# A change to a kernel

A Trainium2 kernel in raw Bass. Each change is traced through the code before it is run; then its result is given, and at the end why.

## The inputs

From the reference program:

~~~python
D_MODEL = 1024
BATCH = 1
SEQ = 1024
DEPTH = 1
DEC_BATCH = 8
DEC_SEQ = 8
PAST_LEN = 2048
PAGE_SIZE = 128
HEAD_DIM = 64
MIX_WIDTH = D_MODEL
ATT_HEADS = MIX_WIDTH // (2 * HEAD_DIM)
ATT_KV_HEADS = ATT_HEADS // 4
ATT_GROUP = ATT_HEADS // ATT_KV_HEADS
WINDOW = 128
ATT_BLOCK = WINDOW
ATT_Q = ATT_HEADS * HEAD_DIM
ATT_KV = ATT_KV_HEADS * HEAD_DIM
DN_HEADS = 8
DN_DK = HEAD_DIM
DN_DV = HEAD_DIM
DN_WIDTH = DN_HEADS * DN_DV
DN_QKV = 2 * DN_HEADS * DN_DK + DN_WIDTH
CONV_W = 4
DN_CHUNK = 64
IN_WIDTH = ATT_Q + 2 * ATT_KV + DN_QKV + DN_WIDTH + 2 * DN_HEADS
N_KEYS = 128
N_EXPERTS = N_KEYS * N_KEYS
PEER_HEADS = 8
PEER_QDIM = 256
PEER_TOPK = 16
PEER_BLOCK = 256
PLE_DIM = 256
EPS = 1e-6
kernel_name = 'hymba_swa_gdn_peer_step'
~~~

The reference program's inputs, by name, type and shape:

~~~text
x_prompt: float32 [1, 1024, 1024]
x_sample: float32 [8, 8, 1024]
p_prompt: float32 [1, 1, 1024, 256]
p_sample: float32 [1, 8, 8, 256]
cache_swa_k: float32 [1, 8, 128, 2, 64]
cache_swa_v: float32 [1, 8, 128, 2, 64]
state_conv: float32 [1, 8, 3, 1536]
state_delta: float32 [1, 8, 8, 64, 64]
norm_mix: float32 [1, 1024]
w_in: float32 [1, 1024, 2832]
conv_w: float32 [1, 4, 1536]
attn_sinks: float32 [1, 8]
dn_a_log: float32 [1, 8]
dn_dt_bias: float32 [1, 8]
dn_norm: float32 [1, 64]
w_out: float32 [1, 1024, 1024]
norm_ffn: float32 [1, 1024]
peer_wq: float32 [1, 1024, 2048]
peer_keys1: float32 [1, 8, 128, 128]
peer_keys2: float32 [1, 8, 128, 128]
peer_u: float32 [1, 16384, 1024]
peer_v: float32 [1, 16384, 1024]
norm_ple: float32 [1, 1024]
ple_in: float32 [1, 256, 1024]
ple_gate: float32 [1, 1024, 1024]
norm_final: float32 [1024]
~~~

## The kernel

This version passes the check below. Parts that the changes do not touch are left out, as marked.

~~~python
import concourse.bass as bass
from concourse import mybir
from contextlib import ExitStack
F32 = mybir.dt.float32
I32 = mybir.dt.int32
U32 = mybir.dt.uint32
ALU = mybir.AluOpType
ACT = mybir.ActivationFunctionType
AXX = mybir.AxisListType.X
P = 128
D = 1024
KD = D // P
# ... lines 13 to 20 left out
DH = 8
PAIRS = DH // 2
DQKV = 3 * DH * HD
CB = DQKV // P
# ... lines 25 to 40 left out
def mixer_block(nc, sems, a, out, h_rows):
    with ExitStack() as ctx:
# ... lines 43 to 46 left out
        bank = [ctx.enter_context(nc.psum_tensor(f"mbank{b}", [P, 512], F32)) for b in range(8)]
# ... lines 48 to 76 left out
        cacc = sb("cacc_sb", [P, CB, P])
        cs = sb("cs_sb", [P, CB, P])
        qT = sb("qT_sb", [P, GRP, P])
        kT = sb("kT_sb", [P, 2 * P])
        kv = sb("kv_sb", [P, 2, P])
        v_old = sb("v_old_sb", [P, P])
        zs = sb("zs_sb", [P, 512])
        ab_raw = sb("ab_raw_sb", [P, 2 * DH])
        sc = sb("att_sc", [P, AH, 2 * WIN])
        am = sb("att_m", [P, 6, AH])
        pT = sb("att_pT", [P, AH, 2, P])
        gt = sb("gate_small", [P, 12, DH])
        rn = sb("m_rn", [P, 3, 16])
        rows = sb("dn_rows", [P, 6, 512])
        vb = sb("dn_vb", [P, 512])
        rT = sb("dn_rT", [P, 5, 4, P])
        s2 = sb("dn_s2", [P, PAIRS, P])
        eg = sb("dn_eg", [P, PAIRS])
        qT_s = qT[:, :, :].rearrange("p c t -> p (c t)")[:, 0:DB * GRP * DS].rearrange("p (b h t) -> p b h t", b=DB, h=GRP)
        x_res = rT[:, 0:2, :, :].rearrange("p a c t -> p (a c t)")
        dt_ = cacc[:, 0:DH, :]
        cs_flat = cs[:, :, :].rearrange("p c t -> p (c t)")
        crow = cs_flat
        sq = cs_flat[:, 0:1024]
        y0, y1, ty = (cs_flat[:, n * 512:(n + 1) * 512] for n in range(3))
        rows_flat = rows[:, :, :].rearrange("p c t -> p (c t)")
        lt = rows_flat[:, 0:1024].rearrange("p (h t) -> p h t", h=DH)
        qk = rows_flat[:, 1024:2048].rearrange("p (h t) -> p h t", h=DH)
        vn = rows[:, 4, :]
        stconv = rows_flat[0:24, 0:DQKV]
        pT_flat = pT[:, :, :, :].rearrange("p h c t -> p (h c t)")
        bt = pT_flat[:, 0:1024].rearrange("p (h t) -> p h t", h=DH)
# ... lines 109 to 115 stand in the diff
        at = [0]
        def over(n):
            at[0] += n
            assert at[0] <= KD * INW
            return w_flat[:, at[0] - n:at[0]]
        s2s = over(DB * PAIRS * P).rearrange("p (b c v) -> p b c v", b=DB, c=PAIRS)
        kgm = over(DB * PAIRS * NS).rearrange("p (b c t) -> p b c t", b=DB, c=PAIRS)
        qgm = over(DB * PAIRS * NS).rearrange("p (b c t) -> p b c t", b=DB, c=PAIRS)
        ktm = over(2 * 512).rearrange("p (r n) -> p r n", r=2)
        kc = over(DB * P).rearrange("p (b n) -> p b n", b=DB)
        vc = over(DB * P).rearrange("p (b n) -> p b n", b=DB)
        kcT = over(DB * P).rearrange("p (b n) -> p b n", b=DB)
        vnew = over(DB * P).rearrange("p (b n) -> p b n", b=DB)
        ssc = over(2 * DB * SKEYS).rearrange("p (b k) -> p b k", k=SKEYS)
        sm = over(6 * 2 * DB).rearrange("p (r n) -> p r n", r=6)
        spT = over(512).rearrange("p (b r) -> p b r", b=2 * DB)
        spTn = over(512).rearrange("p (b r) -> p b r", b=2 * DB)
        egb = over(DB * PAIRS).rearrange("p (b c) -> p b c", b=DB)
        gmb = over(DB * DH).rearrange("p (b c) -> p b c", b=DB)
        sink_s = sb("sink_s", [P, 2])
        names = ("const_in w_dn_in w_in_in w_out_in misc_in consts x_in rms xn_ready xT_ps aT_ready dqkv_ps "
                 "cin_ready kv_ps kv_sb q_ps q_sb z_ps z_sb silu_done conv_done rows_ps sq_done ssq_done rn_sqrt "
                 "soft_in soft_out gate_ready gsum_ps e_in exp_ready drow_ready rT_ps rT_a rT_v gram_ps "
                 "kgs_ps y0_ready b_ready t_ps t_sb zz_ps xx_ready y1_ps y1_sb ty_ps ty_sb yz_ps vn_ready "
                 "o_ps upd_ps osq_done ossq orms dn_ready dnT_ps dnT_sb score_ps sc_ready nm_ready "
                 "prob_done probs_ready pT_ps pT_sb att_ps att_sb proj_ps h_ready h_out sp_passed "
                 "state_out stc_in stc_ps stc_sb cache_in state_in vnew_in kcT_ps kcT_sb over_clear "
                 "ktm_ready supd_ps supd_done conv_ps conv_sb crow_out out_done mm_masked sexp sprobs "
# ... lines 144 to 303 left out
        def _(pe):
# ... lines 305 to 331 left out
            def keys_values(i, r):
                for k in range(KD):
                    t.matmul(bank[3][0:r, 384:400], aT[:, k, 0:r], w_in[:, k, C_AB:INW],
                             start=(k == 0), stop=(k == KD - 1))
                for k in range(KD):
                    t.matmul(bank[3][0:r, 0:256], aT[:, k, 0:r], w_in[:, k, C_K:C_DN],
                             start=(k == 0), stop=(k == KD - 1))
                for k in range(KD):
                    m = t.matmul(bank[3][:, 256:256 + r], w_in[:, k, C_K:C_K + P], aT[:, k, 0:r],
                                 start=(k == 0), stop=(k == KD - 1))
                m.then_inc(s["kv_ps"], 1)
            def z_rows(i, r):
                pe.wait_ge(s["cin_ready"], 3 * i + 2)
                for k in range(KD):
                    m = t.matmul(bank[7][0:r, :], aT[:, k, 0:r], w_in[:, k, C_Z:C_AB],
                                 start=(k == 0), stop=(k == KD - 1))
                m.then_inc(s["z_ps"], 1)
            def front(i):
# ... lines 350 to 354 left out
                keys_values(i, P)
                z_rows(i, P)
            def front_sampled(i, r):
# ... lines 358 to 366 left out
                keys_values(i, r)
                pe.wait_ge(s["conv_sb"], 2)
                for c in range(CB):
                    if c == 8:
                        pe.wait_ge(s["cin_ready"], 3 * i + 1)
                    m = t.transpose(bank[6 + c // 4 % 2][:, (c % 4) * P:(c % 4) * P + r], crow[0:r, c * P:(c + 1) * P], ident[0:r, 0:r])
                    if c % 4 == 3:
                        m.then_inc(s["dqkv_ps"], 1)
                z_rows(i, r)
            def out_products(i, r):
                pe.wait_ge(s["dnT_sb"], i + 1)
                for n in range(2):
                    for k in range(KD):
                        m = t.matmul(bank[2 + n][0:r, :], (attT if k < 4 else dnT)[:, k % 4, 0:r], w_out[:, k, n * 512:(n + 1) * 512],
                                     start=(k == 0), stop=(k == KD - 1))
                    m.then_inc(s["proj_ps"], 1)
            def tile(i, r, sampled, ahead, before):
                pe.wait_ge(s["q_sb"], i + 1)
                pe.wait_ge(s["kv_sb"], i + 1)
                if not sampled:
                    for hh in range(AH):
                        g, p = divmod(hh, GRP)
                        m = t.matmul(bank[hh // 2][:, (hh % 2) * 256:(hh % 2) * 256 + 256],
                                     qT[g * HD:(g + 1) * HD, p, :], kT[g * HD:(g + 1) * HD, :], start=True, stop=True)
                    m.then_inc(s["score_ps"], 1)
                else:
                    pe.wait_ge(s["stc_in"], 16)
                    for c in range(CB):
                        m = t.transpose(bank[3][:, c * 24:(c + 1) * 24], stconv[:, c * P:(c + 1) * P], ident[0:24, 0:24])
                    m.then_inc(s["stc_ps"], 1)
                pe.wait_ge(s["silu_done"], i + 1)
                pe.wait_ge(s["soft_in"], i + 1)
                for c in range(CB):
                    m = t.transpose(bank[4 + c // 4][0:r, (c % 4) * P:(c % 4 + 1) * P], cs[:, c, 0:r], ident[:, :])
                m.then_inc(s["rows_ps"], 1)
                pe.wait_ge(s["gate_ready"], i + 1)
                pe.wait_ge(s["z_sb"], i + 1)
                cum = tri8 if sampled else tri
                same = same8 if sampled else ones
                t.matmul(bank[7][0:r, 0:DH], cum[0:r, 0:r], gt[0:r, 5, :], start=True, stop=True)
                t.matmul(bank[7][0:r, DH:2 * DH], same[0:r, 0:r], gt[0:r, 5, :], start=True, stop=True)
                if sampled:
                    pe.wait_ge(s["mm_masked"], 1)
                    m = t.matmul(bank[7][:, 64:128], ones[0:r, :], gmb[0:r, :, :], start=True, stop=True)
                else:
                    m = t.matmul(bank[7][:, 64:64 + DH], ones[0:r, :], gt[0:r, 5, :], start=True, stop=True)
                    pe.wait_ge(s["sc_ready"], i + 1)
                for hh in range(DH):
                    m = t.matmul(bank[hh // 4][0:r, (hh % 4) * P:(hh % 4) * P + r],
                                 gt[0:r, 5, hh:hh + 1].to_broadcast([r, r]), cum[0:r, 0:r], start=True, stop=True)
                m.then_inc(s["gsum_ps"], 1)
                if before:
                    out_products(i - 1, P)
                    pe.wait_ge(s["h_ready"], i)
                if not sampled:
                    pe.wait_ge(s["probs_ready"], i + 1)
                    pe.wait_ge(s["e_in"], i + 1)
                    for hh in range(AH):
                        for b in range(2):
                            m = t.transpose(bank[hh // 2][:, ((hh % 2) * 2 + b) * P:((hh % 2) * 2 + b + 1) * P],
                                            sc[:, hh, b * P:(b + 1) * P], ident[:, :])
                    m.then_inc(s["pT_ps"], 1)
                pe.wait_ge(s["drow_ready"], i + 1)
# ... lines 430 to 469 left out
                for n in range(n_lv):
                    if ahead and n in gaps:
# ... lines 472 to 475 left out
                    for hh in range(DH):
                        rhs = xx[0:r, hh, 0, 0:r] if n else ident[0:r, 0:r]
                        m = t.matmul(bank[hh // 4][0:r, (hh % 4) * P:(hh % 4) * P + r], bt[0:r, hh, 0:r], rhs,
                                     start=True, stop=True)
                    m.then_inc(s["t_ps"], 1)
                    if ahead and n == 1:
                        pe.wait_ge(s["y0_ready"], i + 1)
                        x_T(i + 1, P)
                    if ahead and n in gaps:
                        dqkv(i + 1, P, gaps[n][1])
                    if n:
                        pe.wait_ge(s["t_sb"], (NX - 1) * i + n)
                        for hh in range(DH):
                            b, o = 2 + hh // 2, (hh % 2) * 256
                            t.matmul(bank[b][0:r, o:o + r], xx[0:r, hh, 1, 0:r], t1[0:r, hh, 0:r], start=True, stop=True)
                            m = t.matmul(bank[b][0:r, o + P:o + P + r], t1[0:r, hh, 0:r], xx[0:r, hh, 1, 0:r], start=True, stop=True)
# ... lines 492 to 499 left out
                if ahead:
                    pe.wait_ge(s["cin_ready"], 3 * i + 6)
                heads(6, lambda hh: xx[0:r, hh, 1, 0:r], y0, s["y1_ps"])
                if ahead:
                    queries(i + 1, P, (0,))
                if not sampled:
                    pe.wait_ge(s["b_ready"], NB * i + NB)
                    pe.wait_ge(s["y1_sb"], i + 1)
                    heads(7, lambda hh: bt[0:r, hh, 0:r], y1, s["ty_ps"])
                    if ahead:
                        queries(i + 1, P, (1,))
                    pe.wait_ge(s["ty_sb"], i + 1)
                    heads(6, lambda hh: xx[0:r, hh, 1, 0:r], ty, s["yz_ps"])
                    if ahead:
                        queries(i + 1, P, (2, 3))
                pe.wait_ge(s["vn_ready"], i + 1)
                for c in range(PAIRS):
                    o = bank[0][0:r, c * P:(c + 1) * P]
                    if sampled:
                        for b in range(DB):
                            t.matmul(o, qgm[:, b, c, :], s2s[:, b, c, :], start=(b == 0), stop=False)
                    else:
                        t.matmul(o, rT[:, 4, c, 0:r], s2[:, c, :], start=True, stop=False)
                    for e in range(2):
                        hh = 2 * c + e
                        m = t.matmul(bank[0][0:r, hh * HD:(hh + 1) * HD], qk[0:r, hh, 0:r],
                                     vn[0:r, hh * HD:(hh + 1) * HD], start=False, stop=(e == 1))
                m.then_inc(s["o_ps"], 1)
                if sampled:
                    for b in range(DB):
                        pe.wait_ge(s["ktm_ready"], b + 1)
                        if b >= 2:
                            pe.wait_ge(s["supd_done"], b - 1)
                        for c in range(PAIRS):
                            m = t.matmul(bank[1 + b % 2][:, c * P:(c + 1) * P], ktm[0:r, b % 2, c * P:(c + 1) * P],
                                         vn[0:r, c * P:(c + 1) * P], start=True, stop=True)
                        m.then_inc(s["supd_ps"], 1)
                else:
                    for c in range(PAIRS):
                        m = t.matmul(bank[1][:, c * P:(c + 1) * P], rows[0:r, 5, c * P:(c + 1) * P],
                                     vn[0:r, c * P:(c + 1) * P], start=True, stop=True)
# ... lines 541 to 553 stand in the diff
                    m = t.transpose(bank[1 + b // 4][:, (b % 4) * P:(b % 4 + 1) * P], kc[:, b, :], ident[:, :])
                m.then_inc(s["kcT_ps"], 1)
                pe.wait_ge(s["kcT_sb"], 1)
                for b in range(DB):
                    for g in range(2):
                        o = (b % 3) * SKEYS
                        q = qT[:, :, :].rearrange("p c t -> p (c t)")[g * HD:(g + 1) * HD, b * GRP * DS:(b + 1) * GRP * DS]
                        bk = bank[1 + 3 * g + b // 3]
                        t.matmul(bk[0:GRP * DS, o:o + WIN], q, kcT[g * HD:(g + 1) * HD, b, :], start=True, stop=True)
                        m = t.matmul(bk[0:GRP * DS, o + WIN:o + SKEYS], q,
                                     kT[g * HD:(g + 1) * HD, P + b * DS:P + (b + 1) * DS], start=True, stop=True)
                m.then_inc(s["score_ps"], 1)
                pe.wait_ge(s["sprobs"], 1)
                for n in range(2 * DB):
                    t.transpose(bank[1][:, n * 32:(n + 1) * 32], ssc[0:32, n, 0:WIN], ident[0:32, 0:32])
                    m = t.transpose(bank[2][0:DS, n * 32:(n + 1) * 32], ssc[0:32, n, WIN:SKEYS], ident[0:32, 0:32])
                m.then_inc(s["pT_ps"], 1)
                pe.wait_ge(s["pT_sb"], TILES + 1)
                pe.wait_ge(s["vnew_in"], 16 * DB)
                for b in range(DB):
                    for g in range(2):
                        n = b * 2 + g
                        o = bank[3][g * HD:(g + 1) * HD, n * 32 % 512 - g * 32:n * 32 % 512 - g * 32 + 32]
                        t.matmul(o, vc[:, b, g * HD:(g + 1) * HD], spT[:, n, :], start=True, stop=False)
                        m = t.matmul(o, vnew[0:DS, b, g * HD:(g + 1) * HD], spTn[0:DS, n, :], start=False, stop=True)
                m.then_inc(s["att_ps"], 1)
                pe.wait_ge(s["att_sb"], TILES + 1)
            NB = len(LEVELS)
# ... lines 582 to 600 left out
        def _(act):
            ac = nc.scalar
            row = lambda ap, n: ap.rearrange("(o n) -> o n", o=1).to_broadcast([P, n])
# ... lines 604 to 609 left out
            with nc.allow_non_contiguous_dma(reason="small weights onto the partitions"):
# ... lines 611 to 613 left out
                for hh in range(AH):
                    gg, p = divmod(hh, GRP)
                    act.dma_start(sink_s[p * DS:(p + 1) * DS, gg:gg + 1],
                                   a["attn_sinks"][0:1, hh:hh + 1].to_broadcast([DS, 1])).then_inc(s["const_in"], 16)
            act.wait_ge(s["consts"], 1)
            act.wait_ge(s["const_in"], 16 * (6 + 1 + TAPS + AH))
            ac.activation(neg_a[:, :], neg_a[:, :], ACT.Exp)
            act.drain()
            ac.mul(neg_a[:, :], neg_a[:, :], -1.0)
            def x_rms(i, r):
                act.wait_ge(s["x_in"], 16 * (i + 1))
                ac.activation(aT[0:r, :, :].rearrange("p k t -> p (k t)"), x[0:r, :], ACT.Square, accum_out=st[0:r, 0:1])
                act.drain()
                ac.activation(st[0:r, 1:2], st[0:r, 0:1], ACT.Sqrt, scale=1.0 / D, bias=eps[0:r, :]).then_inc(s["rms"], 1)
            def conv_in(i, r, sampled, b):
                act.wait_ge(s["dqkv_ps"], 3 * i + b + 1)
                if sampled:
                    src = bank[6 + b % 2][:, :].rearrange("p (c t) -> p c t", c=4)[:, :, 0:r].rearrange("p c (q t) -> p c q t", t=DS)
                    for c in range(4):
                        dst = cin[:, b * 4 + c, 0:DB * 11].rearrange("p (q t) -> p q t", t=11)[:, :, 3:11]
                        m = ac.activation(dst, src[:, c], ACT.Copy)
                else:
                    m = ac.activation(cin[:, b * 4:b * 4 + 4, 3:3 + P],
                                      bank[6 + b % 2][:, :].rearrange("p (c t) -> p c t", c=4), ACT.Copy)
                m.then_inc(s["cin_ready"], 1)
            def queries(i, r, sampled):
                act.wait_ge(s["q_ps"], i + 1)
                if sampled:
                    for p in range(GRP):
                        m = ac.activation(qT_s[:, :, p, :], bank[2][:, p * P:p * P + NS].rearrange("p (b t) -> p b t", b=DB), ACT.Copy, scale=HD ** -0.5)
# ... lines 644 to 658 stand in the diff
                    for n, b in enumerate((0, 1, 4)):
                        act.wait_ge(s["conv_ps"], 2 + n)
                        m = ac.activation(crow[0:r, n * 512:(n + 1) * 512], bank[b][0:r, :], ACT.Copy)
                    m.then_inc(s["conv_sb"], 1)
# ... lines 663 to 669 stand in the diff
                    for c in range(CB):
                        m = ac.activation(cin[:, c, 0:DB * 11].rearrange("p (q t) -> p q t", t=11)[:, :, 0:3],
# ... lines 672 to 681 stand in the diff
                act.drain()
                ac.activation(gt[0:r, 2, :], gt[0:r, 2, :], ACT.Ln, bias=one[0:r, :]).then_inc(s["soft_out"], 1)
                act.wait_ge(s["rows_ps"], i + 1)
                for n in range(2):
                    m = ac.activation(sq[0:r, n * 512:(n + 1) * 512], bank[4 + n][0:r, :], ACT.Square)
                m.then_inc(s["sq_done"], 1)
                act.wait_ge(s["ssq_done"], i + 1)
                ac.activation(rn[0:r, 1, :], rn[0:r, 0, :], ACT.Sqrt, bias=eps[0:r, :]).then_inc(s["rn_sqrt"], 1)
                if not sampled:
                    act.wait_ge(s["nm_ready"], i + 1)
                    for hh in range(AH):
                        ac.activation(sc[:, hh, :], sc[:, hh, :], ACT.Exp, bias=am[:, 2, hh:hh + 1], accum_out=am[:, 4, hh:hh + 1])
                    act.drain()
                    ac.activation(am[:, 3, :], am[:, 3, :], ACT.Exp).then_inc(s["prob_done"], 1)
                act.wait_ge(s["e_in"], i + 1)
                ac.activation(gt[0:r, 8, :], gt[0:r, 6, :], ACT.Exp)
                ac.activation(gt[0:r, 9, :], gt[0:r, 7, :], ACT.Exp)
                if sampled:
                    ac.activation(egb[:, :, :], egb[:, :, :], ACT.Exp)
                else:
                    ac.activation(eg[:, :], eg[:, :], ACT.Exp)
                ac.activation(dt_[0:r, :, 0:r], dt_[0:r, :, 0:r], ACT.Exp).then_inc(s["exp_ready"], 1)
                if not sampled:
                    act.wait_ge(s["pT_ps"], i + 1)
                    for b in range(4):
                        m = ac.activation(pT[:, 2 * b:2 * b + 2, :, :], bank[b][:, :].rearrange("p (h c t) -> p h c t", h=2, c=2), ACT.Copy)
                    m.then_inc(s["pT_sb"], 1)
                act.wait_ge(s["rT_ps"], 2 * i + 2)
                for n, b in ((1, 4), (2, 5), (4, 0)):
                    m = ac.activation(rT[:, n, :, 0:r], bank[b][:, :].rearrange("p (c t) -> p c t", c=4)[:, :, 0:r], ACT.Copy)
                m.then_inc(s["rT_a"], 1)
                if not sampled:
                    act.wait_ge(s["att_ps"], i + 1)
                    ac.activation(attT[:, :, :], bank[1][:, :].rearrange("p (c t) -> p c t", c=4), ACT.Copy)
                    ac.activation(kT[:, 0:P], kT[:, P:2 * P], ACT.Copy)
                    ac.activation(v_old[:, :], kv[:, 1, :], ACT.Copy)
                    ac.activation(dist[:, 0:WIN], dist_old[:, :], ACT.Copy).then_inc(s["att_sb"], 1)
                if ahead:
                    x_rms(i + 1, P)
                n_lv = 3 if sampled else len(LEVELS) - 1
                for n in range(1, n_lv):
                    act.wait_ge(s["t_ps"], NX * i + n + 1)
                    for b in range(2):
                        m = ac.activation(t1[0:r, 4 * b:4 * b + 4, 0:r],
                                          bank[b][0:r, :].rearrange("p (c t) -> p c t", c=4)[:, :, 0:r], ACT.Copy)
                    m.then_inc(s["t_sb"], 1)
                    if ahead and n in (3, 4, 5):
                        conv_in(i + 1, P, False, n - 3)
                if not sampled:
                    act.wait_ge(s["y1_ps"], i + 1)
                    ac.activation(y1[0:r, :], bank[6][0:r, :], ACT.Copy).then_inc(s["y1_sb"], 1)
                    act.wait_ge(s["ty_ps"], i + 1)
                    ac.activation(ty[0:r, :], bank[7][0:r, :], ACT.Copy).then_inc(s["ty_sb"], 1)
                if ahead:
                    queries(i + 1, P, False)
                act.wait_ge(s["o_ps"], i + 1)
                ac.activation(sq[0:r, 0:512], bank[0][0:r, :], ACT.Square).then_inc(s["osq_done"], 1)
# ... lines 739 to 745 stand in the diff
                        m = ac.activation(kcT[:, 4 * b:4 * b + 4, :], bank[1 + b][:, :].rearrange("p (c t) -> p c t", c=4), ACT.Copy)
                    m.then_inc(s["kcT_sb"], 1)
                    act.wait_ge(s["nm_ready"], TILES + 1)
                    ac.activation(ssc[0:32, :, :], ssc[0:32, :, :], ACT.Exp)
                    ac.activation(sm[0:32, 3, :], sm[0:32, 3, :], ACT.Exp).then_inc(s["sexp"], 1)
                    act.wait_ge(s["pT_ps"], TILES + 1)
                    ac.activation(spT[:, :, :], bank[1][:, :].rearrange("p (n r) -> p n r", r=32), ACT.Copy)
                    ac.activation(spTn[0:DS, :, :], bank[2][0:DS, :].rearrange("p (n r) -> p n r", r=32), ACT.Copy).then_inc(s["pT_sb"], 1)
                    act.wait_ge(s["att_ps"], TILES + 1)
                    for p in range(GRP):
                        src = bank[3][:, :].rearrange("p (b g r) -> p b g r", b=DB, g=2)[:, :, 0, p * DS:(p + 1) * DS]
                        m = ac.activation(attT[:, p, 0:NS].rearrange("p (b t) -> p b t", b=DB), src, ACT.Copy)
                    m.then_inc(s["att_sb"], 1)
                if not sampled and not ahead:
# ... lines 760 to 767 stand in the diff
            tile(TILES - 1, P, False, False)
            act.wait_ge(s["conv_ps"], 1)
            for b in range(3):
                m = ac.activation(stage3[0:3, b * 512:(b + 1) * 512], bank[b][0:3, :], ACT.Copy)
            m.then_inc(s["conv_sb"], 1)
            act.wait_ge(s["conv_sb"], 1)
            act.dma_start(out["c_p"][0, 0], stage3[0:3, :]).then_inc(s["misc_in"], 16)
            act.wait_ge(s["misc_in"], 16)
            front(TILES, NS, True)
            tile(TILES, NS, True, False)
        @block.vector
        def _(dve):
            v = nc.vector
            def bc(ap, n):
                sh = list(ap.shape)
                return ap.rearrange("p (h o) -> p h o", o=1).to_broadcast([sh[0], sh[1], n])
            def hd(ap):
                return ap.rearrange("p (h d) -> p h d", d=HD)
            dve.wait_ge(s["consts"], 1)
            dve.wait_ge(s["const_in"], 16 * (6 + 1 + TAPS + AH))
            def x_norm(i, r):
                dve.wait_ge(s["rms"], i + 1)
                v.reciprocal(st[0:r, 2:3], st[0:r, 1:2])
                dve.drain()
                v.tensor_scalar(xn[0:r, :], x[0:r, :], st[0:r, 2:3], None, ALU.mult).then_inc(s["xn_ready"], 1)
            def x_T(i, r):
                dve.wait_ge(s["xT_ps"], i + 1)
                for b in range(2):
# ... lines 796 to 798 left out
            def conv(i, sampled, b, taps):
                if taps[0] == 0:
                    dve.wait_ge(s["cin_ready"], 3 * i + b + 1)
                for j in taps:
                    for c in range(4 * b, 4 * b + 4):
                        if sampled:
                            src = cin[:, c, 0:DB * 11].rearrange("p (q t) -> p q t", t=11)[:, :, j:j + DS]
                            dst = cacc[:, c, 0:NS].rearrange("p (q t) -> p q t", t=DS)
                        else:
                            src, dst = cin[:, c, j:j + P], cacc[:, c, :]
# ... lines 809 to 814 left out
                if b == 2 and taps[-1] == TAPS - 1:
                    m.then_inc(s["conv_done"], 1)
# ... lines 817 to 826 left out
            def residual(i, r, n, sampled=False):
                dve.wait_ge(s["proj_ps"], 2 * i + n + 1)
                if n == 0:
                    dve.wait_ge(s["xres_in"], 16 * (i + 1))
                m = v.tensor_tensor(h[0:r, n * 512:(n + 1) * 512], x_res[0:r, n * 512:(n + 1) * 512], bank[2 + n][0:r, :], ALU.add)
                if n == 1:
                    if sampled:
                        m = v.memset(h[r:P, :], 0.0)
                    m.then_inc(s["h_ready"], 1)
            def tile(i, r, sampled, ahead, before):
# ... lines 837 to 841 left out
                v.tensor_tensor(gt[0:r, 1, :], gt[0:r, 0, :], gt[0:r, 1, :], ALU.max).then_inc(s["soft_in"], 1)
# ... lines 843 to 850 left out
                if sampled:
                    dve.drain()
                    dve.wait_ge(s["over_clear"], 1)
                    v.tensor_tensor(gmb[0:r, :, :], gt[0:r, 5, :].rearrange("p (o h) -> p o h", o=1).to_broadcast([r, DB, DH]),
                                    bc(seq_of[0:r, :], DH), ALU.mult).then_inc(s["mm_masked"], 1)
                if not sampled:
                    dve.wait_ge(s["score_ps"], i + 1)
                    for hh in range(AH):
                        m = v.scalar_tensor_tensor(sc[:, hh, :], dist[:, :], SLOPE[hh],
                                                   bank[hh // 2][:, (hh % 2) * 256:(hh % 2 + 1) * 256], ALU.mult, ALU.add)
                    m.then_inc(s["sc_ready"], 1)
                    dve.drain()
                    v.tensor_reduce(am[:, 0, :], sc[:, :, :], AXX, ALU.max)
                    dve.drain()
                    v.tensor_tensor(am[:, 1, :], am[:, 0, :], sinks[:, :], ALU.max)
                    dve.drain()
                    v.tensor_tensor(am[:, 3, :], sinks[:, :], am[:, 1, :], ALU.subtract)
                    v.tensor_scalar(am[:, 2, :], am[:, 1, :], -1.0, None, ALU.mult).then_inc(s["nm_ready"], 1)
                dve.wait_ge(s["sq_done"], i + 1)
                v.tensor_reduce(rn[0:r, 0, :], hd(sq[0:r, :]), AXX, ALU.add).then_inc(s["ssq_done"], 1)
                dve.wait_ge(s["gsum_ps"], i + 1)
                v.tensor_copy(gt[0:r, 6, :], bank[7][0:r, 0:DH])
                dve.drain()
                v.tensor_tensor(gt[0:r, 7, :], bank[7][0:r, DH:2 * DH], gt[0:r, 6, :], ALU.subtract)
                for c in range(2):
                    if sampled:
                        v.tensor_copy(egb[c * HD:(c + 1) * HD, :, :],
                                      bank[7][c * HD:(c + 1) * HD, 64:128].rearrange("p (b h e) -> p b h e", b=DB, e=2)[:, :, :, c])
                    else:
                        v.tensor_copy(eg[c * HD:(c + 1) * HD, :],
                                      bank[7][c * HD:(c + 1) * HD, 64:64 + DH].rearrange("p (h e) -> p h e", e=2)[:, :, c])
                for hh in range(DH):
# ... lines 883 to 890 stand in the diff
                    dve.drain()
                    v.reciprocal(am[:, 0, :], am[:, 5, :])
                    dve.drain()
                    v.tensor_tensor(sc[:, :, :], sc[:, :, :], bc(am[:, 0, :], 2 * WIN), ALU.mult).then_inc(s["probs_ready"], 1)
                dve.wait_ge(s["rn_sqrt"], i + 1)
                v.reciprocal(rn[0:r, 2, :], rn[0:r, 1, :])
                dve.drain()
                dve.wait_ge(s["exp_ready"], i + 1)
                v.tensor_scalar(gt[0:r, 10, :], rn[0:r, 2, 0:DH], HD ** -0.5, None, ALU.mult)
                v.tensor_tensor(gt[0:r, 11, :], rn[0:r, 2, DH:16], gt[0:r, 4, :], ALU.mult)
                v.tensor_tensor(gt[0:r, 7, :], rn[0:r, 2, DH:16], gt[0:r, 9, :], ALU.mult)
                dve.drain()
# ... lines 903 to 908 stand in the diff
                    if before and n == 0:
                        residual(i - 1, P, 1)
                v.tensor_tensor(hd(vb[0:r, :]), hd(bank[6][0:r, :]), bc(gt[0:r, 4, :], HD), ALU.mult).then_inc(s["drow_ready"], 1)
                cum = tri8 if sampled else tri
                v.tensor_tensor(dt_[0:r, :, 0:r], dt_[0:r, :, 0:r],
                                cum[0:r, 0:r].rearrange("p (o t) -> p o t", o=1).to_broadcast([r, DH, r]), ALU.mult)
                dve.wait_ge(s["rT_ps"], 2 * i + 1)
                for n, b in ((0, 6), (3, 7)):
                    m = v.tensor_copy(rT[:, n, :, 0:r], bank[b][:, :].rearrange("p (c t) -> p c t", c=4)[:, :, 0:r])
                m.then_inc(s["rT_v"], 1)
                if sampled:
                    dve.drain()
                    dve.wait_ge(s["rT_a"], TILES + 1)
                    for b in range(DB):
                        v.tensor_copy(kgm[:, b, :, b * DS:(b + 1) * DS], rT[:, 3, :, b * DS:(b + 1) * DS])
                        m = v.tensor_copy(qgm[:, b, :, b * DS:(b + 1) * DS], rT[:, 4, :, b * DS:(b + 1) * DS])
                    m.then_inc(s["mm_masked"], 1)
                dve.wait_ge(s["gram_ps"], i + 1)
                for b in range(2):
                    v.tensor_tensor(lt[0:r, b:DH:2, 0:r], bank[2 + b][0:r, :].rearrange("p (c t) -> p c t", c=4)[:, :, 0:r],
                                    dt_[0:r, b:DH:2, 0:r], ALU.mult)
                    v.tensor_tensor(qk[0:r, b:DH:2, 0:r], bank[4 + b][0:r, :].rearrange("p (c t) -> p c t", c=4)[:, :, 0:r],
                                    dt_[0:r, b:DH:2, 0:r], ALU.mult)
                dve.drain()
                def cut(n):
                    v.tensor_tensor(bt[0:r, :, 0:r], lt[0:r, :, 0:r],
                                    level[0:r, n, 0:r].rearrange("p (o t) -> p o t", o=1).to_broadcast([r, DH, r]),
                                    ALU.mult).then_inc(s["b_ready"], 1)
                cut(0)
                dve.wait_ge(s["kgs_ps"], i + 1)
# ... lines 939 to 951 stand in the diff
                        if ahead:
                            x_norm(i + 1, P)
                    else:
                        if n + 1 < (n_lv if sampled else n_lv + 1):
                            cut(n + 1)
                        if ahead and n == 4:
                            conv(i + 1, False, 0, (0, 1, 2))
                        if ahead and n == 5:
                            conv(i + 1, False, 0, (3,))
                            conv(i + 1, False, 1, (0, 1))
                        dve.wait_ge(s["zz_ps"], (NX - 1) * i + n)
                        for b in range(4):
                            xv = xx[0:r, 2 * b:2 * b + 2, :, 0:r]
                            zv = bank[2 + b][0:r, :].rearrange("p (h c t) -> p h c t", h=2, c=2)[:, :, :, 0:r]
                            m = v.tensor_tensor(xv, xv, zv, ALU.subtract)
                        m.then_inc(s["xx_ready"], 1)
                        if ahead and n == 1:
                            x_T(i + 1, P)
                if sampled:
                    dve.wait_ge(s["y1_ps"], i + 1)
                    v.tensor_copy(vn[0:r, :], bank[6][0:r, :]).then_inc(s["vn_ready"], 1)
                else:
                    if ahead:
                        conv(i + 1, False, 1, (2, 3))
                    dve.wait_ge(s["yz_ps"], i + 1)
                    v.tensor_tensor(vn[0:r, :], y1[0:r, :], bank[6][0:r, :], ALU.subtract).then_inc(s["vn_ready"], 1)
                    v.tensor_tensor(s2n[:, :, :], s2[:, :, :], bc(eg[:, :], P), ALU.mult)
                    if ahead:
# ... lines 980 to 1000 left out
                v.tensor_tensor(hd(dn[0:r, :]), hd(bank[0][0:r, :]), bc(rn[0:r, 2, 0:DH], HD), ALU.mult)
                dve.drain()
                v.tensor_tensor(hd(dn[0:r, :]), hd(dn[0:r, :]),
                                dnn[0:r, :].rearrange("p (o d) -> p o d", o=1).to_broadcast([r, DH, HD]), ALU.mult)
                dve.drain()
                v.tensor_tensor(dn[0:r, :], dn[0:r, :], zs[0:r, :], ALU.mult).then_inc(s["dn_ready"], 1)
                if ahead:
# ... lines 1008 to 1020 left out
            def sampled_softmax():
# ... lines 1022 to 1028 left out
                sk = sink_s[0:32, :].rearrange("p (o g) -> p o g", o=1).to_broadcast([32, DB, 2])
# ... lines 1030 to 1032 left out
                v.tensor_tensor(as_bg(sm[0:32, 3, :]), sk, as_bg(sm[0:32, 1, :]), ALU.subtract)
                v.tensor_tensor(ssc[0:32, :, :], ssc[0:32, :, :], bc(sm[0:32, 1, :], SKEYS), ALU.subtract).then_inc(s["nm_ready"], 1)
# ... lines 1035 to 1049 left out
            for n in range(2):
                residual(TILES - 1, P, n)
            front(TILES, NS, True)
            tile(TILES, NS, True, False, False)
            for n in range(2):
                residual(TILES, NS, n, sampled=True)
def peer_block(nc, sems, a, out, h_rows):
# ... lines 1057 to 1061 left out
    with ExitStack() as ctx:
# ... lines 1063 to 1066 left out
        bank = [ctx.enter_context(nc.psum_tensor(f"pbank{b}", [P, 512], F32)) for b in range(8)]
# ... lines 1068 to 1130 left out
        def _(sp):
            sp.dma_start(keys[:, 0:16:2, :], a["peer_keys1"][0].rearrange("h n d -> n h d")).then_inc(s["k_in"], 16)
            sp.dma_start(keys[:, 1:16:2, :], a["peer_keys2"][0].rearrange("h n d -> n h d")).then_inc(s["k_in"], 16)
            sp.dma_start(g_ffn[:, :], a["norm_ffn"].to_broadcast([P, D])).then_inc(s["k_in"], 16)
# ... lines 1135 to 1142 left out
            sp.dma_start(g_fin[:, :], a["norm_final"].rearrange("(o n) -> o n", o=1).to_broadcast([P, D])).then_inc(s["g_in"], 16)
# ... lines 1144 to 1281 left out
        def _(act):
# ... lines 1283 to 1285 left out
            for b in range(4):
                m = ac.activation(keysT[:, 4 * b:4 * b + 4, :], bank[b][:, :].rearrange("p (c t) -> p c t", c=4), ACT.Copy)
# ... lines 1288 to 1293 left out
            def tokens_T(i):
                act.wait_ge(s["cT_ps"], i + 1)
                for b in range(2):
                    m = ac.activation(cT[:, 4 * b:4 * b + 4, :], bank[6 + b][:, :].rearrange("p (c t) -> p c t", c=4), ACT.Copy)
                m.then_inc(s["cT_sb"], 1)
            def queries(i):
                for b in range(4):
                    act.wait_ge(s["q_ps"], 4 * i + b + 1)
                    ac.activation(qT[:, 4 * b:4 * b + 4, :], bank[4 + b % 2][:, :].rearrange("p (c t) -> p c t", c=4), ACT.Copy).then_inc(s["q_sb"], 1)
            def scores(i):
                act.wait_ge(s["s_ps"], i + 1)
                for b in range(4):
                    m = ac.activation(sco[:, 4 * b:4 * b + 4, :], bank[4 + b][:, :].rearrange("p (c t) -> p c t", c=4), ACT.Copy)
# ... lines 1307 to 1312 left out
            def gate_sigmoid(i, r):
                act.wait_ge(s["enT_ps"], i + 1)
                ac.activation(pleT[:, :, 0:r], bank[6][:, 0:PLE].rearrange("p (k t) -> p k t", k=PB)[:, :, 0:r], ACT.Copy).then_inc(s["pT_sb"], 1)
# ... lines 1316 to 1324 left out
            def take_over(i):
                ac.activation(c_cur[:, :], c_nxt[:, :], ACT.Copy).then_inc(s["cur_ready"], 1)
# ... lines 1327 to 1329 left out
            def diagonals(i, r):
                act.wait_ge(s["w_ready"], i + 1)
                act.sem_inc(s["act_passed"], 1)
                with act.Fori(0, SLOTS // STEP) as j:
                    for n, k in enumerate(ON_PE):
                        act.wait_ge(used[k % RING], turn(i, 1, j, k // RING))
                        act.sem_inc(s["act_passed"], 1)
                        ac.activation(diag[0:r, n, 0:r], ident[0:r, 0:r], ACT.Copy,
# ... lines 1338 to 1378 left out
        def _(dve):
# ... lines 1380 to 1387 left out
            def best(i, j):
# ... lines 1389 to 1402 left out
                v.tensor_tensor(cand[:, :, :], v1[:, 0, :].rearrange("p (a o) -> p a o", o=1).to_broadcast([P, TOPK, TOPK]),
                                v1[:, 1, :].rearrange("p (o b) -> p o b", o=1).to_broadcast([P, TOPK, TOPK]), ALU.add)
# ... lines 1405 to 1421 left out
                for f in range(2):
                    v.tensor_tensor(eq[:, f], cabf[:, f, :].rearrange("p (k o) -> p k o", o=1).to_broadcast([P, TOPK, TOPK]),
                                    iota16[:, :].rearrange("p (o a) -> p o a", o=1).to_broadcast([P, TOPK, TOPK]), ALU.is_equal)
                dve.drain()
                for f in range(2):
                    v.tensor_tensor(eq[:, f], eq[:, f],
                                    x1f[:, f, :].rearrange("p (o a) -> p o a", o=1).to_broadcast([P, TOPK, TOPK]), ALU.mult)
# ... lines 1429 to 1433 left out
                v.tensor_scalar(sc_all[:, bass.ds(j * TOPK, TOPK)], sc16[:, :], sc16[:, 0:1], None, ALU.subtract)
                dve.drain()
            def gates(i):
# ... lines 1437 to 1442 left out
                v.tensor_tensor(gate[:, :].rearrange("p (h k) -> p h k", k=TOPK), by_head,
                                gs[:, 1, :].rearrange("p (h o) -> p h o", o=1).to_broadcast([P, PH, TOPK]), ALU.mult)
# ... lines 1445 to 1465 left out
            def gate_T(i, r):
                dve.wait_ge(s["enT_ps"], i + 1)
                for b in range(2):
                    m = v.tensor_tensor(cT[:, 4 * b:4 * b + 4, 0:r], bank[4 + b][:, :].rearrange("p (k t) -> p k t", k=4)[:, :, 0:r],
                                        g_ple[:, 4 * b:4 * b + 4].rearrange("p (k o) -> p k o", o=1).to_broadcast([P, 4, r]), ALU.mult)
# ... lines 1471 to 1580 left out
~~~

## The check

Each version is built for the chip and then run in the instruction-level simulator with its race detector on. The run must end, and the outputs must be finite and agree with the reference within bounds. A version can fail by a data race, a semaphore race, a deadlock, NaN or inf, wrong values, a read of memory that it has not written, or a refusal by the build. The simulator fills memory that was never written with NaN and refuses most reads of bytes that still belong to an earlier tile.

## Change 1, to the kernel above

~~~diff
--- before.py
+++ after.py
@@ -109,7 +109,7 @@
         t1 = pT_flat[:, 1024:2048].rearrange("p (h t) -> p h t", h=DH)
         xx = sc[:, :, :].rearrange("p h (c t) -> p h c t", c=2)
         sc_flat = sc[:, :, :].rearrange("p h t -> p (h t)")
-        z_raw, dn = sc_flat[:, 0:512], sc_flat[:, 512:1024]
+        dn = sc_flat[:, 0:512]
         dnT = xh[:, 512:1024].rearrange("p (c t) -> p c t", c=4)
         s2n = vb[:, :].rearrange("p (c t) -> p c t", c=PAIRS)
         stage3 = cin[:, :, :].rearrange("p c t -> p (c t)")[:, 0:DQKV]
@@ -541,13 +541,14 @@
                     m.then_inc(s["upd_ps"], 1)
                 if ahead:
                     keys_values(i + 1, P)
-                    z_rows(i + 1, P)
                 pe.wait_ge(s["dn_ready"], i + 1)
                 if sampled:
                     sampled_attention()
                 for c in range(4):
                     m = t.transpose(bank[5][:, c * P:c * P + r], dn[0:r, c * P:(c + 1) * P], ident[0:r, 0:r])
                 m.then_inc(s["dnT_ps"], 1)
+                if ahead:
+                    z_rows(i + 1, P)
             def sampled_attention():
                 pe.wait_ge(s["cache_in"], 32)
                 for b in range(DB):
@@ -644,15 +645,19 @@
                 else:
                     m = ac.activation(qT[:, :, 0:r], bank[2][:, :].rearrange("p (c t) -> p c t", c=GRP)[:, :, 0:r], ACT.Copy, scale=HD ** -0.5)
                 m.then_inc(s["q_sb"], 1)
-            def keys_values_z(i, r, sampled):
+            def keys_values(i, r, sampled):
                 act.wait_ge(s["kv_ps"], i + 1)
                 if sampled:
                     act.wait_ge(s["state_out"], 16 * (2 + DH))
                 ac.activation(kT[:, P:P + r], bank[3][:, 256:256 + r], ACT.Copy)
                 ac.activation(ab_raw[0:r, :], bank[3][0:r, 384:400], ACT.Copy)
                 ac.activation(kv[0:r, :, :], bank[3][0:r, 0:256].rearrange("p (c t) -> p c t", c=2), ACT.Copy).then_inc(s["kv_sb"], 1)
+            def z_gate(i, r):
                 act.wait_ge(s["z_ps"], i + 1)
-                ac.activation(z_raw[0:r, :], bank[7][0:r, :], ACT.Copy).then_inc(s["z_sb"], 1)
+                ac.activation(zs[0:r, :], bank[7][0:r, :], ACT.Silu).then_inc(s["z_sb"], 1)
+            def after_conv(i, r):
+                act.wait_ge(s["conv_done"], i + 1)
+                ac.activation(cs[:, :, 0:r], cacc[:, :, 0:r], ACT.Silu).then_inc(s["silu_done"], 1)
             def front(i, r, sampled):
                 x_rms(i, r)
                 if sampled:
@@ -663,7 +668,8 @@
                 for b in range(3):
                     conv_in(i, r, sampled, b)
                 queries(i, r, sampled)
-                keys_values_z(i, r, sampled)
+                keys_values(i, r, sampled)
+                z_gate(i, r)
             def tile(i, r, sampled, ahead):
                 if sampled:
                     act.wait_ge(s["stc_ps"], 1)
@@ -672,10 +678,7 @@
                                           bank[3][:, c * 24:(c + 1) * 24].rearrange("p (q t) -> p q t", t=3), ACT.Copy)
                     m.then_inc(s["stc_sb"], 1)
                     act.wait_ge(s["crow_out"], 16 * DB)
-                act.wait_ge(s["conv_done"], i + 1)
-                ac.activation(cs[:, :, 0:r], cacc[:, :, 0:r], ACT.Silu).then_inc(s["silu_done"], 1)
-                act.wait_ge(s["z_sb"], i + 1)
-                ac.activation(zs[0:r, :], z_raw[0:r, :], ACT.Silu)
+                    after_conv(i, r)
                 act.wait_ge(s["soft_in"], i + 1)
                 ac.activation(gt[0:r, 2, :], gt[0:r, 1, :], ACT.Exp, scale=-1.0)
                 ac.activation(gt[0:r, 3, :], ab_raw[0:r, DH:2 * DH], ACT.Exp, scale=-1.0)
@@ -739,7 +742,8 @@
                 act.wait_ge(s["ossq"], i + 1)
                 ac.activation(rn[0:r, 1, 0:DH], rn[0:r, 0, 0:DH], ACT.Sqrt, scale=1.0 / HD, bias=eps[0:r, :]).then_inc(s["orms"], 1)
                 if ahead:
-                    keys_values_z(i + 1, P, False)
+                    keys_values(i + 1, P, False)
+                    after_conv(i + 1, P)
                 if sampled:
                     act.wait_ge(s["kcT_ps"], 1)
                     for b in range(2):
@@ -760,8 +764,11 @@
                     act.wait_ge(s["h_out"], 16 * i)
                 act.wait_ge(s["dnT_ps"], i + 1)
                 ac.activation(dnT[:, :, 0:r], bank[5][:, :].rearrange("p (c t) -> p c t", c=4)[:, :, 0:r], ACT.Copy).then_inc(s["dnT_sb"], 1)
+                if ahead:
+                    z_gate(i + 1, P)
             NX = len(LEVELS) - 1
             front(0, P, False)
+            after_conv(0, P)
             act.wait_ge(s["consts"], 2)
             with act.Fori(0, TILES - 1) as i:
                 tile(i, P, False, True)
@@ -883,8 +890,6 @@
                     m = v.tensor_scalar(dt_[0:r, hh, 0:r], bank[hh // 4][0:r, (hh % 4) * P:(hh % 4) * P + r],
                                         gt[0:r, 6, hh:hh + 1], 0.0, ALU.subtract, ALU.min)
                 m.then_inc(s["e_in"], 1)
-                if before:
-                    residual(i - 1, P, 0)
                 if not sampled:
                     dve.wait_ge(s["prob_done"], i + 1)
                     v.tensor_tensor(am[:, 5, :], am[:, 4, :], am[:, 3, :], ALU.add)
@@ -903,6 +908,8 @@
                 v.tensor_tensor(gt[0:r, 0, :], gt[0:r, 11, :], gt[0:r, 8, :], ALU.mult)
                 v.tensor_tensor(gt[0:r, 1, :], gt[0:r, 10, :], gt[0:r, 8, :], ALU.mult)
                 dve.drain()
+                if before:
+                    residual(i - 1, P, 0)
                 for n, b, f in ((1, 5, rn[0:r, 2, DH:16]), (2, 5, gt[0:r, 11, :]), (0, 4, gt[0:r, 10, :]),
                                 (3, 5, gt[0:r, 0, :]), (4, 4, gt[0:r, 1, :]), (5, 5, gt[0:r, 7, :])):
                     v.tensor_tensor(hd(rows[0:r, n, :]), hd(bank[b][0:r, :]), bc(f, HD), ALU.mult)
@@ -939,13 +946,14 @@
                 v.tensor_tensor(y0[0:r, :], vb[0:r, :], bank[6][0:r, :], ALU.subtract).then_inc(s["y0_ready"], 1)
                 ident_b = ident[0:r, 0:r].rearrange("p (o t) -> p o t", o=1)
                 n_lv = 3 if sampled else len(LEVELS) - 1
+                dve.drain()
+                v.tensor_tensor(xx[0:r, :, 1, 0:r], ident_b.to_broadcast([r, DH, r]), bt[0:r, :, 0:r], ALU.subtract)
                 for n in range(n_lv):
                     dve.wait_ge(s["t_ps"], NX * i + n + 1)
                     if n == 0:
                         for b in range(2):
-                            v.tensor_tensor(xx[0:r, 4 * b:4 * b + 4, 0, 0:r], ident_b.to_broadcast([r, 4, r]),
+                            m = v.tensor_tensor(xx[0:r, 4 * b:4 * b + 4, 0, 0:r], ident_b.to_broadcast([r, 4, r]),
                                             bank[b][0:r, :].rearrange("p (c t) -> p c t", c=4)[:, :, 0:r], ALU.subtract)
-                        m = v.tensor_tensor(xx[0:r, :, 1, 0:r], ident_b.to_broadcast([r, DH, r]), bt[0:r, :, 0:r], ALU.subtract)
                         m.then_inc(s["xx_ready"], 1)
                         dve.drain()
                         cut(n + 1)
~~~

### Trace

1. The diff, hunk by hunk.
 - `z_raw` goes. `dn` moves from `sc_flat[:, 512:1024]` to `sc_flat[:, 0:512]`.
 - PE: `z_rows(i + 1, P)` (bank 7, `z_ps`) moves behind the `dnT` transposes (bank 5, `dnT_ps`).
 - ACT: `keys_values_z` splits. `z_gate` applies Silu from bank 7 straight into `zs` and increments `z_sb`. `after_conv` applies Silu from `cacc` into `cs` and increments `silu_done`.
 - ACT `front`: calls `keys_values`, then `z_gate`.
 - ACT `tile` head: `after_conv` remains only when sampled; the old `z_sb` wait and the SBUF Silu go.
 - ACT after `orms`: `keys_values(i+1)`, `after_conv(i+1)`.
 - ACT end of tile: `z_gate(i+1)` after the `dnT` copy. `after_conv(0, P)` comes after `front(0)`.
 - DVE: `residual(i - 1, P, 0)` (banks 2, `x_res`, `h`) moves from behind `e_in` to just before the `rows` loop.
 - DVE: the `xx[..., 1, ...]` write moves ahead of the first `t_ps` wait, with a drain. `xx_ready` hangs on the second half of `xx[..., 0, ...]`.

2. `dn` at its new place. `xx` views `sc` as 8 heads of 256 columns, so `dn` now covers heads 0 and 1 instead of 2 and 3. Can PE still be reading those heads when DVE writes `dn`? The last `xx` reads in a prompt tile are `heads(6, ... xx ..., ty, s["yz_ps"])`, and DVE waits `yz_ps` before `vn`. A sampled tile ends its reads at `y1_ps`, also waited. The Trainium skill says MATMULs complete in program order, so these waits cover all earlier reads. Closed.

3. Next writer of `sc` columns 0:512. In tile i+1, DVE writes `sc` after `score_ps`; PE issues those products behind the `dn` transposes. For the sampled tile the first printed writer is `xx`, after `kgs_ps`, also later on PE. The deleted `z_raw` write and its read no longer use these columns. Closed.

4. `z_rows(i+1)` in bank 7. It waits `cin_ready` at 3(i+1)+2; for i=0 that is 5, which says `conv_in(1, b=1)` has read bank 7. The later writer there is `heads(7, ..., ty_ps)`; its reader ACT increments `ty_sb`, waited by PE before `yz_ps`. The next PE writes in bank 7 are the gate sums of tile i+1, behind `pe.wait_ge(s["z_sb"], i + 1)` in that tile's numbering. No reader or writer overlaps the new interval. `start=(k == 0)` opens the group, so stale bits are cleared.

5. `zs` is now written during tile i. Might DVE still read `zs` for `dn`? The reading instruction is `v.tensor_tensor(dn..., zs...).then_inc(s["dn_ready"], 1)`. PE waits `dn_ready`, transposes, increments `dnT_ps`; ACT waits `dnT_ps` at i+1 before its copy and only then runs `z_gate(i + 1, P)`. Closed. The sampled front runs after ACT has passed the `dnT_ps` wait of tile TILES-1, which covers that write too. The next DVE read of `zs` comes after `orms` of the next tile, incremented by a later ACT instruction. PSUM input and SBUF output are legal for ACT.

6. Counts. `z_sb`: front(0) gives 1; loop tile 0 gives 2, a middle tile i gives i+2, the last, TILES-2, gives TILES; the sampled front gives TILES+1. PE asks i+1 in tile i. `silu_done`: `after_conv(0)` gives 1, loop tile i gives i+2, ending at TILES; the sampled tile gives TILES+1. Tile TILES-1 adds none and needs TILES. `conv_done` waits follow the same index. All agree.

7. Early Silu into `cs`. `cs_flat` also holds `y0`, `y1`, `ty` (0:1536) and `sq`. `after_conv(i + 1)` writes all 12×128 = 1536 columns. PE reads of `y0`, `y1` and `ty` end before `yz_ps`. DVE reads `y0` nowhere in the printed remainder, and `y1` only for `vn`, before `vn_ready`. ACT writes `sq[0:r, 0:512]` after `o_ps`, DVE reduces it and ACT waits `ossq` before the new write. So every printed holder is finished. The next `sq` write waits `rows_ps`, after PE has read `cs`. Closed.

8. `cacc` against `dt_`. `dt_` shares channels 0 to 7. The early Silu waits `conv_done` for tile i+1. DVE overwrites the area as `dt_` only after `gsum_ps` of tile i+1, and PE reached that past `silu_done`. Sound.

9. Does ACT block forever in `after_conv(i + 1)`? It needs the last taps of group 2, whose input is `cin_ready` 3(i+1)+3, produced by `conv_in` at level n=5, already done. DVE passes `orms`, which ACT has incremented. The last convolution calls fall in lines 980 to 1000 or 1008 to 1020, which are left out; printed DVE lines up to `dn_ready` wait for nothing ACT does later. PE needs `dn_ready` from DVE, not the ACT copy, so `dnT_ps` arrives. For `z_gate`, PE runs `z_rows` right after the transposes with its wait already met. No printed cycle.

10. `aT` under the delayed `z_rows(i+1)`. The next write of `aT` on ACT is `x_rms(i + 2)` in tile i+1, after `z_gate(i + 1)` waited `z_ps`. DVE's later `x_T` follows `xT_ps`, which follows on PE. `w_in` is only overlaid for the sampled tile; `z_ps` still totals TILES+1 there. Closed.

11. Later `residual(i - 1, P, 0)`. PE stands at `pe.wait_ge(s["h_ready"], i)` after `out_products`. Before the residual, DVE now waits `prob_done`, `rn_sqrt`, `exp_ready`. ACT gives all three before waiting `pT_ps`: `nm_ready` and `e_in` precede them on DVE. The second residual, which carries `h_ready`, already stood behind these waits. No cycle. Bank 2 stays untouched, since PE cannot reach `pT_ps` transposes until `h_ready`. `x_res` in `rT[:, 0:2]` is rewritten by ACT only after the second `rT_ps` and by DVE later. The `gt` values used by `rows` still have the drain in front.

12. Early `xx[..., 1, ...]`. It reads `bt`, written by `cut(0)`; `dve.drain()` stands between. `sc` held probabilities for the `pT_ps` transposes, which PE finished before `kgs_ps`, already waited. PE reads `bt` at the same time, read against read. `cut(1)` rewrites `bt` after a drain. Is the write covered by `xx_ready`? The increment sits on a later DVE instruction; the skill calls the queue strict FIFO and describes a pipeline flush after each operation, while warning that this flush does not make same-engine reads safe. The dependent reader here is PE, behind a semaphore on the later instruction, with the `t_ps` wait and one more write between. The margin is two instructions past the early write.

13. Remaining doubts are the omitted convolution tail and any omitted alias of `zs`. No printed line shows a fault in either. The riskiest access is the early `cs` write, closed by `act.wait_ge(s["ossq"], i + 1)` together with the `yz_ps` chain; next is `zs`, closed by `dnT_ps`. The arithmetic is the same Silu on the same fp32 values. The forecast is a pass.

Verdict before the run: it passes the check (chance of passing: 87 in 100).

### Result

The version failed with a data race.

~~~text
PsumBankConflict: PSUM bank conflict (core 0): PE WRITE(mbank5) and the earlier Activation READ(mbank5) both use PSUM bank 5, partitions 0-31, and nothing orders them: the earlier instruction is Activation instruction #87 and engine PE is only synchronized with Activation instructions through #86.
Prior Instruction I-2642 : ACT Activation wait:S[mixer_dnT_ps]>=R[Activation_tmp_2530] out=[dt.float32@x_and_h_set+512:[[1024, 128], [1, 512]]] in=[dt.float32@mbank5_set:[[512, 128], [1, 512]], 0, 1, 0] func=ActivationFunctionType.Copy  update:S[mixer_dnT_sb]++1
Current Instruction I-1040 :  PE Matmult out=[dt.float32@mbank5_set:[[512, 128], [1, 128]]] in=[dt.float32@m_ident_set:[[128, 128], [1, 128]], dt.float32@cs_sb_set+512:[[1536, 128], [1, 128]]] start_tensor_calc=True stop_tensor_calc=True is_transpose=True tile_size=(128, 128) tile_position=(0, 0) 
~~~

## Trying a fix

The message sets a PE write of bank 5 against Activation instruction #87, the `dnT` copy that increments `dnT_sb`; PE is synchronized only through #86. The PE matmult reads `cs_sb_set+512`, so it is the `c = 4` transpose of `cs` in the next tile, behind `silu_done` and `soft_in`. Before the change, ACT incremented `silu_done` at the tile head, after the previous `dnT` copy. Change 1 puts `after_conv(i + 1, P)` in front of that copy, so `silu_done` no longer covers it. `z_sb` does cover it, because `z_gate(i + 1, P)` follows the copy, but PE waits for it only behind these transposes. With both left in bank 5, a repair has to order the copy before them. Raising the existing `z_sb` wait does that and keeps the early Silu. Bank 7 keeps its protection.

~~~diff
--- before.py
+++ after.py
@@ -397,9 +397,9 @@
                 pe.wait_ge(s["silu_done"], i + 1)
                 pe.wait_ge(s["soft_in"], i + 1)
+                pe.wait_ge(s["z_sb"], i + 1)
                 for c in range(CB):
                     m = t.transpose(bank[4 + c // 4][0:r, (c % 4) * P:(c % 4 + 1) * P], cs[:, c, 0:r], ident[:, :])
                 m.then_inc(s["rows_ps"], 1)
                 pe.wait_ge(s["gate_ready"], i + 1)
-                pe.wait_ge(s["z_sb"], i + 1)
                 cum = tri8 if sampled else tri
                 same = same8 if sampled else ones
~~~

`z_sb` at `i + 1` follows the previous tile's `dnT` copy on ACT, so the bank 5 transposes are ordered behind it. The count is unchanged. No cycle appears: ACT reaches `z_gate` with only `dnT_ps` and `z_ps` from PE, both issued before the new tile; the sampled front also increments `z_sb` before it waits for `stc_ps`. The remaining risk is a second fault in left-out convolution lines, which the first one may have hidden. Chance of passing: 86 in 100.

The patched version passed the check.

The pass confirms the order on bank 5 and shows no second fault; the patched version was not run on a chip. The patch cures the fault and adds slightly more order than needed: the `cs` transposes now also wait for the z Silu. It gives up that overlap and keeps the whole change. One correction: the forecast lets ACT reach `z_gate` "with only `dnT_ps` and `z_ps` from PE"; in the same tile ACT also waits for others, such as `o_ps` and `kv_ps`, which PE likewise increments before the new tile.

## Why change 1 failed

The rule is in the message and on the Trainium skill's PSUM page: a TensorE write and a ScalarE read in one bank and quadrant must be ordered by a semaphore. Before the change these lines were protected only by the place of the `silu_done` increment in ACT's queue. A chip has the same gap: an overlap raises `PSUM_COLLISION` and spoils the read, though it need not overlap on every run.

The trace in hindsight. No step visited bank 5's next writer. Step 1 listed "bank 5, `dnT_ps`", and steps 4, 5 and 7 followed bank 7, `zs` and `cs`, but the move of `silu_done` was tested for races only on the buffers the Silu touches. Step 6 counted its values ("All agree") without asking which earlier ACT instructions the increment had covered by its place in the queue. Step 13 was therefore wrong to name the convolution tail and an alias of `zs` as the remaining doubts, to rank the early `cs` write as the riskiest access, and to forecast a pass.

The printed code was enough to raise the fault. Of PE's printed waits between the `dnT` transposes and the next tile's `cs` transposes, ACT increments `cin_ready`, `q_sb`, `kv_sb` and `silu_done`, all ahead of the copy; `dnT_sb` is waited only in the later `out_products`, and `z_sb` only behind the transposes. `soft_in` comes from DVE, and some DVE lines before it are left out, but the message shows that it brings no order with the copy.

Step 12's close by a "margin" of two instructions is a weak reason for an order, though the patched version passed with that write in place.

To carry over. When an increment moves earlier on its engine, list the instructions it used to stand behind, such as a PSUM copy, and check that the waiting engine is still ordered behind each, directly or through another engine, before it makes an access that conflicts with theirs, in PSUM or in SBUF.
